# A change to a kernel

A Trainium2 kernel in raw Bass. Each change is traced through the code before it is run; then its result is given, and at the end why.

## The inputs

From the reference program:

~~~python
D_MODEL = 1024
BATCH = 1
SEQ = 1024
DEPTH = 2
CHUNK = 64
N_META = 16
S5_WIDTH = D_MODEL // 2
S5_GROUP = 16
S5_GROUPS = S5_WIDTH // S5_GROUP
S5_STATE = 64
S5_DT_MIN = 1e-3
S5_DT_MAX = 1e-1
DA_HEADS = 4
DA_HEAD_DIM = 64
DA_WIDTH = DA_HEADS * 2 * DA_HEAD_DIM
Q_BLOCK = 128
D_RNN = 1280
LRU_BLOCKS = 10
LRU_BLOCK_W = D_RNN // LRU_BLOCKS
CONV_WIDTH = 4
LRU_C = 8.0
N_GROUPS = 4
EXPERTS_PER_GROUP = 8
N_EXPERTS = N_GROUPS * EXPERTS_PER_GROUP
TOP_K_FINE = 2
D_EXPERT = 512
EXPERT_BLOCK = 128
ALPHA = (2 * DEPTH) ** 0.25
BETA = (8 * DEPTH) ** -0.25
LN_EPS = 1e-5
NEG_INF = -1e30
kernel_name = "hybrid_s5_diffattn_rglru_hmoe_block"
F32 = jnp.float32
~~~

The reference program's inputs, by name, type and shape:

~~~text
x: float32 [1, 1024, 1024]
meta: float32 [16, 1024]
l0_ln1_g: float32 [1024]
l0_ln1_b: float32 [1024]
l0_w_in: float32 [1024, 2048]
l0_s5_lambda_re: float32 [32, 64]
l0_s5_lambda_im: float32 [32, 64]
l0_s5_log_dt: float32 [32]
l0_s5_b_re: float32 [32, 64, 16]
l0_s5_b_im: float32 [32, 64, 16]
l0_s5_c_re: float32 [32, 16, 64]
l0_s5_c_im: float32 [32, 16, 64]
l0_s5_d: float32 [512]
l0_s5_w_glu: float32 [512, 512]
l0_s5_b_glu: float32 [512]
l0_da_lq1: float32 [64]
l0_da_lk1: float32 [64]
l0_da_lq2: float32 [64]
l0_da_lk2: float32 [64]
l0_da_subln_g: float32 [128]
l0_w_out: float32 [1024, 1024]
l0_ln2_g: float32 [1024]
l0_ln2_b: float32 [1024]
l0_moe_w_coarse: float32 [1024, 4]
l0_moe_b_coarse: float32 [4]
l0_moe_w_fine: float32 [4, 1024, 8]
l0_moe_b_fine: float32 [4, 8]
l0_moe_w_gate: float32 [32, 1024, 512]
l0_moe_w_up: float32 [32, 1024, 512]
l0_moe_w_down: float32 [32, 512, 1024]
l1_ln1_g: float32 [1024]
l1_ln1_b: float32 [1024]
l1_w_in: float32 [1024, 2560]
l1_conv_w: float32 [4, 1280]
l1_conv_b: float32 [1280]
l1_lru_w_a: float32 [10, 128, 128]
l1_lru_b_a: float32 [1280]
l1_lru_w_x: float32 [10, 128, 128]
l1_lru_b_x: float32 [1280]
l1_lru_lambda: float32 [1280]
l1_w_out: float32 [1280, 1024]
l1_ln2_g: float32 [1024]
l1_ln2_b: float32 [1024]
l1_moe_w_coarse: float32 [1024, 4]
l1_moe_b_coarse: float32 [4]
l1_moe_w_fine: float32 [4, 1024, 8]
l1_moe_b_fine: float32 [4, 8]
l1_moe_w_gate: float32 [32, 1024, 512]
l1_moe_w_up: float32 [32, 1024, 512]
l1_moe_w_down: float32 [32, 512, 1024]
~~~

## The kernel

This version passes the check below. Parts that the changes do not touch are left out, as marked.

~~~python
from contextlib import ExitStack
import numpy as np
import concourse.bass as bass
from concourse import mybir
P = 128
F32 = mybir.dt.float32
I32 = mybir.dt.int32
U32 = mybir.dt.uint32
ALU = mybir.AluOpType
ACT = mybir.ActivationFunctionType
AX_X = mybir.AxisListType.X
ds = bass.ds
D = 1024
KD = D // P
N_META = 16
SEQ = 1024
T = N_META + SEQ
TILES = [(0, N_META)] + [(N_META + P * i, P) for i in range(SEQ // P)]
NT = len(TILES)
# ... lines 20 to 25 left out
HEADS = 4
HEAD_DIM = 64
LAM_INIT = 0.2
NEG = -1e30
# ... lines 30 to 43 left out
class Place:
    def __init__(self, nc, start):
        self.nc, self.at = nc, start
    def __call__(self, name, shape, dt=F32):
        self.at = (self.at + 31) // 32 * 32
        t = self.nc.alloc_sbuf_tensor_at(name, [P] + shape, dt, offset=self.at)
        self.at += int(np.prod(shape)) * 4
        assert self.at <= self.nc.sbuf_usable_end, (name, self.at)
        return t
class Order:
    def __init__(self, eng, sem):
        self.eng, self.sem, self.base, self.k = eng, sem, 0, 0
    def __call__(self, ins, wait=True):
# ... lines 57 to 63 left out
        self.outer, self.per = self.base + self.k, per
# ... lines 65 to 70 left out
def make_constants(nc, K):
    made = K.sem("identity_made")
    with nc.Block() as block:
        @block.gpsimd
        def _(pool):
            pool.memset(K.ident[:], 0.0).then_inc(made, 1)
            pool.wait_ge(made, 1)
            pool.affine_select(out=K.ident[:], in_=K.ident[:], compare_op=ALU.not_equal, fill=1.0, base=0,
                               pattern=[[-1, P]], channel_multiplier=1).then_inc(made, 1)
            pool.wait_ge(made, 2)
def s5_and_projections(nc, K, A):
    yT, qT, kT, v_rows = K.yT, K.qT, K.kT, K.v_rows
# ... lines 83 to 93 left out
    at = Place(nc, K.free_loop)
    u = at("s5_u", [S5_PAIRS, STEPS])
    loop_at = at.at
    X = [[at(f"s5_x{b}{c}", [4, 2, WIN + 1]) for c in range(2)] for b in range(2)]
    tv, tg = ([at(f"s5_t{x}{i}", [2, 2, WIN]) for i in range(2)] for x in "vg")
    loop_end = at.at
    gate = Place(nc, loop_at)("glu_gate", [4, T])
    tokens = [Place(nc, loop_at + 16640 + 4096 * i)(f"v_tokens{i}", [KD, P]) for i in range(2)]
    CA, Mt = at("s5_ca", [S5_PAIRS, LEAP + 1, 2, 32]), at("s5_m", [S5_PAIRS, LEAP, 32])
    hT = at("hT", [KD, LEAP, STEPS])
# ... lines 104 to 109 stand in the diff
    c_rows = [pre(f"s5_c_rows{c}", [4, 2, 64]) for c in range(2)]
    small = {n: pre("s5_" + n, [S5_PAIRS]) for n in (
        "dt", "lr", "xr", "ph", "n", "r", "rc", "mag", "nr", "den", "b")}
    S = lambda n: small[n][:]
# ... lines 114 to 117 left out
    assert pre.at <= loop_end
    sem = lambda n: K.sem("s5_" + n)
    (cleared, small_loaded, b_loaded, c_loaded, bias_loaded, lam_rows_ready, lam_turned, lam_ready, dt_ready, x_ready, mag_ready,
     angle_ready, sin_ready, f_ready, x_turned, hT_low, hT_high, c_turned, ca_cleared, m_cleared, w_cleared, c_ready, ca_ready) = map(sem, (
        "cleared", "small_loaded", "b_loaded", "c_loaded", "bias_loaded", "lam_rows_ready", "lam_turned", "lam_ready", "dt_ready",
# ... lines 123 to 132 stand in the diff
    w_in = A["l0_w_in"].rearrange("(k p) c -> p k c", p=P)
    NC, N_U, N_QK = len(CHUNKS), S5_PAIRS, 2 * HEADS * LEAP
# ... lines 135 to 156 left out
    with ExitStack() as ctx:
        psum = lambda n: ctx.enter_context(nc.psum_tensor(n, [P, 512], F32))
        pa, py = [psum(f"s5_pa{i}") for i in range(2)], [psum(f"s5_py{i}") for i in range(2)]
        pb_all = ctx.enter_context(nc.psum_tensor("s5_pb", [P, 4, 512], F32))
        pb = [pb_all[:, i, :] for i in range(4)]
        block = ctx.enter_context(nc.Block())
        @block.sync
        def _(sp):
            for i in range(NT):
                src = meta if i == 0 else x[P * (i - 1):P * i, :]
                sp.dma_start(rows_of(i), src).then_inc(x_loaded[i], 16)
            sp.dma_start(ring[0][:], w_in[:, :, 0:512]).then_inc(w_loaded[0], 16)
            with nc.allow_non_contiguous_dma(reason="small parameters"):
                for t, n in ((b_re, "l0_s5_b_re"), (b_im, "l0_s5_b_im")):
                    sp.dma_start(t[:], A[n].rearrange("(s two) p h -> (two p) s h", two=2)).then_inc(b_loaded, 16)
                for c, n in enumerate(("l0_s5_c_re", "l0_s5_c_im")):
                    for two in range(2):
                        sp.dma_start(c_rows[c][:, :, two, :], A[n].rearrange("(t j) h p -> (j h) t p", j=8)).then_inc(c_loaded, 16)
                sp.dma_start(b_glu[:], A["l0_s5_b_glu"].rearrange("(t p) -> p t", p=P)).then_inc(bias_loaded, 16)
            sp.dma_start(ring[1][:], w_in[:, :, 512:1024]).then_inc(w_loaded[1], 16)
            sp.wait_ge(a_ready, N_U)
            sp.dma_start(ring[0][:], w_in[:, :, 1024:1536]).then_inc(w_loaded[2], 16)
            sp.wait_ge(a_ready, N_U + N_QK // 2)
# ... lines 180 to 185 stand in the diff
            pe.transpose(pa[0][:, 0:P], lam_rows[:], K.ident[:]).then_inc(lam_turned, 1)
            for i, (t0, m) in enumerate(TILES):
# ... lines 188 to 203 left out
            pe.wait_ge(lam_ready, 1)
# ... lines 205 to 305 left out
        def _(act):
# ... lines 307 to 328 left out
            def copy_c():
                act.wait_ge(c_turned, 1)
                act.wait_ge(ca_cleared, 1)
                for c in range(2):
                    for two in range(2):
                        rows = slice(64 * two, 64 * two + 64)
# ... lines 335 to 347 left out
            def lags(_):
                act.wait_ge(m_cleared, 1)
                for q in range(4):
                    act.wait_ge(lag_ready, q + 1)
                    lag = py[q % 2][:].rearrange("p (s d h) -> p s d h", s=4, d=LEAP)
                    for r in range(LEAP):
                        rows = slice(32 * r, 32 * r + 32)
# ... lines 355 to 390 left out
        def _(dve):
# ... lines 392 to 460 left out
            for two in range(2):
                rows = slice(64 * two, 64 * two + 64)
# ... lines 463 to 490 left out
            for st in range(S5_STEPS):
# ... lines 492 to 507 left out
                for w in range(2):
# ... lines 509 to 518 left out
                    if w == 0:
# ... lines 520 to 525 left out
                        do(tt(G[0][:, :, 1, 0], carry[:, 0, :], carry[:, 1, :], ALU.subtract), wait=False)
                        do(tt(G[1][:, :, 1, 0], carry[:, 2, :], carry[:, 3, :], ALU.add))
            def gather_tokens(i):
                t0, m = TILES[i]
                if i == 0:
                    dve.wait_ge(y_ready, 4 * LEAP)
                    dve.wait_ge(h_ready, S5_STEPS)
                if i >= 2:
                    dve.wait_ge(a_ready, N_U + N_QK + i - 1)
                dve.tensor_copy(tokens[i % 2][:, :, 0:m].rearrange("p k (c j) -> p k j c", j=LEAP), hT[:, :, :, t0 // LEAP:(t0 + m) // LEAP]).then_inc(tokens_ready, 1)
            for i in range(6):
                gather_tokens(i)
            for j, (o, c) in enumerate(CHUNKS):
                if 6 + j < NT:
                    gather_tokens(6 + j)
# ... lines 541 to 546 stand in the diff
            tt = pool.tensor_tensor
            pool.memset(CA[:], 0.0).then_inc(ca_cleared, 1)
            pool.memset(Mt[:], 0.0).then_inc(m_cleared, 1)
# ... lines 550 to 559 left out
            for two in range(2):
                rows = slice(64 * two, 64 * two + 64)
                tt(w_state[rows, 1, :, :, 16 * two:16 * two + 16], by_state(g1)[rows], by_state(g2)[rows], ALU.add).then_inc(w_im_ready, 1)
# ... lines 563 to 573 left out
            pool.sem_inc(ca_ready, 1)
            for st in range(S5_STEPS):
                b, p0 = (st // 2) % 2, 2 * (st % 2)
                G = [X[b][c][:, p0:p0 + 2, :, 0:WIN] for c in range(2)]
                cj, sj = (t[:, 2 * st:2 * st + 2, 0:WIN].unsqueeze(2).to_broadcast([P, 2, 2, WIN]) for t in (cs, sn))
                pool.wait_ge(g_ready, st + 1)
                do(tt(tg[0][:], G[1], sj, ALU.mult), wait=False)
                do(tt(tg[1][:], G[0], sj, ALU.mult))
                do(tt(G[0], G[0], cj, ALU.mult), wait=False)
                do(tt(G[1], G[1], cj, ALU.mult))
# ... lines 584 to 589 stand in the diff
    K.free_da = at.at
    PROBS, LAG = 3, 2
# ... lines 592 to 612 stand in the diff
    groups = [-(-(qi + 1) // PER) for _, qi in units]
    first_group = [sum(groups[:u]) for u in range(U + 1)]
    tails = [sum(qi == NT - 1 for _, qi in units[:u]) for u in range(U + 1)]
    with ExitStack() as ctx:
# ... lines 617 to 667 stand in the diff
                        for c in range(2):
# ... lines 669 to 674 stand in the diff
                n = first_group[u] + j
                if j == 0:
                    pe.wait_ge(w_ready, u + 1)
                if n:
                    pe.wait_ge((turned_a, turned_v)[(n - 1) % 2], (n - 1) // 2 + 1)
                for kt in range(PER * j, min(PER * j + PER, qi + 1)):
                    k0, kk = TILES[kt]
                    last = pe.transpose(tp[0:kk, kt % PER, 0:m], w[u % 2][0:m, k0:k0 + kk], K.ident[0:m, 0:m])
                last.then_inc(turned, 1)
            def weigh(u, j):
                hd, qi = units[u]
                m = TILES[qi][1]
                n = first_group[u] + j
# ... lines 688 to 695 stand in the diff
                if j == groups[u] - 1:
                    last.then_inc(o_ready, 1)
# ... lines 698 to 703 stand in the diff
                    if 0 <= u - LAG < U and j < groups[u - LAG]:
                        weigh(u - LAG, j)
            for i in range(NT):
                q0, m = TILES[i]
                pe.wait_ge(on_ready, i + 1)
                if i >= 2:
                    pe.wait_ge(oT_copied, i - 1)
                for h in range(HEADS):
                    last = pe.transpose(S[i % 2][:, P * h:P * h + m], o_sb[0:m, i, P * h:P * h + P], K.ident[0:m, 0:m])
                last.then_inc(oT_ready, 1)
        def copies(eng, op, u, parity, done):
            qi = units[u][1]
            m = TILES[qi][1]
            for j in range(groups[u]):
# ... lines 718 to 720 left out
                eng.wait_ge(turned, n + 1)
                if u >= 2:
                    eng.wait_ge(o_ready, u - 1)
                k0, k1 = PER * j, min(PER * j + PER, qi + 1)
                whole = [k for k in range(k0, k1) if TILES[k][1] == P]
                if k0 == 0:
                    ins = op(wT[u % 2][0:N_META, 0, 0:m], tp[0:N_META, 0, 0:m])
                    if not whole:
                        ins.then_inc(done, 1)
                if whole:
# ... lines 731 to 750 stand in the diff
                act.wait_ge(o_ready, u + 1)
                act.mul(o_sb[0:m, qi, P * hd:P * hd + P], po[0:m, :], r[0:m, u % 4, 0:1]).then_inc(o_copied, 1)
            for u in range(-1, U + LAG):
                if u + 1 < U:
                    exps(u + 1, 0)
                if 0 <= u - LAG + 1 < U:
                    copies(act, act.copy, u - LAG + 1, 0, turned_a)
                if u + 1 < U:
                    exps(u + 1, 1)
                if 0 <= u - LAG < U:
# ... lines 761 to 767 stand in the diff
                act.mul(K.daT[:, :, q0:q0 + m], S[i % 2][:, 0:512].rearrange("p (h q) -> p h q", h=HEADS)[:, :, 0:m], g[:, 0:1]).then_inc(oT_copied, 1)
        @block.vector
        def _(dve):
# ... lines 771 to 807 stand in the diff
                do(dve.reciprocal(ru, lu))
                do(dve.scalar_tensor_tensor(out=nl[0:m, u % 2:u % 2 + 1], in0=lu[:, 0:1], scalar=nlam[0:m, :], in1=ru[:, 1:2], op0=ALU.mult, op1=ALU.mult))
                if u >= 2:
                    dve.wait_ge(turned, first_group[u - 1])
                dve.scalar_tensor_tensor(out=w[u % 2][0:m, 0:n], in0=prob[1][0:m, 0:n], scalar=nl[0:m, u % 2:u % 2 + 1], in1=prob[0][0:m, 0:n],
                                         op0=ALU.mult, op1=ALU.add).then_inc(w_ready, 1)
            def square(u):
                hd, qi = units[u]
                m = TILES[qi][1]
                dve.wait_ge(o_copied, u + 1)
                if u >= 2:
                    dve.wait_ge(squared, u - 1)
                o = o_sb[0:m, qi, P * hd:P * hd + P]
                dve.tensor_tensor_reduce(sq[0:m, u % 2, :], o, o, 1.0, 0.0, ALU.mult, ALU.add, ss[0:m, qi, hd:hd + 1]).then_inc(squared, 1)
            for u in range(-1, U + LAG + 1):
# ... lines 823 to 828 stand in the diff
                    copies(dve, dve.tensor_copy, u - LAG + 1, 1, turned_v)
                if 0 <= u - LAG - 1 < U:
                    square(u - LAG - 1)
            dve.wait_ge(squared, U)
            dve.tensor_scalar(ss[:], ss[:], 1.0 / P, LN_EPS, ALU.mult, ALU.add).then_inc(ms_ready, 1)
            dve.wait_ge(sd_ready, 1)
            do(dve.reciprocal(rs[:], rs[:]))
            for i in range(NT):
                v = o_sb[:, i, :].rearrange("p (h e) -> p h e", h=HEADS)
                dve.tensor_tensor(v, v, bc(rs[:, i, :], P), ALU.mult).then_inc(on_ready, 1)
            dve.wait_ge(on_ready, NT)
def load_rows(eng, buf, source, i, sem):
    m = TILES[i][1]
    eng.dma_start(buf[0:m, :], source(i)).then_inc(sem, 16)
class Norm:
    def __init__(self, nc, K, name, at, first=0):
        self.K, self.nc, self.first = K, nc, first
        self.st, self.mv, self.ve, self.sd = (at(f"{name}_{n}", [w]) for n, w in (
            ("stats", 12), ("mean_var", 2), ("var_eps", 1), ("dev", 1)))
        self.rs = at(name + "_rec_dev", [2])
        self.gain, self.bias = at(name + "_gain", [D]), at(name + "_bias", [D])
        self.var_ready, self.dev_ready, self.scales_ready, self.gained, self.scaled, self.h_ready, self.params = (
            K.sem(f"{name}_{n}") for n in ("var_ready", "dev_ready", "scales_ready", "gained", "scaled", "h_ready", "params"))
# ... lines 852 to 854 left out
    def vector(self, dve, do, i, read=None):
# ... lines 856 to 891 left out
def load_w_out(sp, K, layer):
    w, loaded = K.w_out[layer], K.w_out_loaded[layer]
# ... lines 894 to 896 left out
class Projection:
    def __init__(self, nc, K, A, layer, slices, at, residual, first, po, pt, pl):
        L = f"l{layer}"
        self.nc, self.K, self.A, self.layer, self.slices, self.residual, self.first = nc, K, A, layer, slices, residual, first
        self.n = NT - first
        self.po, self.pt, self.pl = po, pt, pl
# ... lines 903 to 909 left out
        sem = lambda n: K.sem(f"{L}_out_{n}")
        self.w_out, self.w_loaded = K.w_out[layer], K.w_out_loaded[layer]
        self.r_loaded, self.res_loaded = sem("r_loaded"), [sem("res_loaded0"), sem("res_loaded1")]
        self.o_ready, self.z_done, self.order, self.turned, self.zT_ready, self.lg_ready, self.lg_done, self.consts, self.wg_ready, self.sums_ready = map(sem, (
            "o_ready", "z_done", "order", "turned", "zT_ready", "lg_ready", "lg_done", "consts", "wg_ready", "sums_ready"))
        self.stored = nc.alloc_semaphore(f"{L}_h1_stored")
        K.h1_stored = self.stored, 16 * self.n
    def short(self, j):
        return TILES[self.first + j][1] <= 32
    def sync(self, sp):
        A, L, K = self.A, f"l{self.layer}", self.K
# ... lines 921 to 937 left out
        A, L, wr, rb = self.A, f"l{self.layer}", self.wr, self.rb
        with self.nc.allow_non_contiguous_dma(reason="router weights"):
# ... lines 940 to 947 left out
    def tensor(self, pe, last_slice=None):
        K, ns, po, pt, pl, n, first = self.K, len(self.slices), self.po, self.pt, self.pl, self.n, self.first
# ... lines 950 to 1025 left out
    def vector(self, dve):
        K, norm, n, first = self.K, self.norm, self.n, self.first
        do = Order(dve, self.order)
        do(dve.memset(K.logits[:, 0, :], 0.0))
        def rows(j):
# ... lines 1031 to 1053 left out
        def logits(j):
            i = first + j
            m, rs = TILES[i][1], norm.rs[:, i % 2:i % 2 + 1]
# ... lines 1057 to 1085 left out
def project_and_norm(nc, K, A, layer, slices, at, residual):
    L = f"l{layer}"
    with ExitStack() as ctx:
        po = [[ctx.enter_context(nc.psum_tensor(f"{L}_po{b}{h}", [P, 512], F32)) for h in range(2)] for b in range(2)]
        pt = [ctx.enter_context(nc.psum_tensor(f"{L}_pt{h}", [P, 4, P], F32)) for h in range(2)]
        pl = [ctx.enter_context(nc.psum_tensor(f"{L}_pl{b}", [P, 512], F32)) for b in range(2)]
        project = Projection(nc, K, A, layer, slices, at, residual, 0, po, pt, pl)
        block = ctx.enter_context(nc.Block())
        @block.sync
        def _(sp):
            project.sync(sp)
        @block.tensor
        def _(pe):
            project.tensor(pe)
        @block.scalar
        def _(act):
            project.scalar(act)
        @block.vector
        def _(dve):
            project.vector(dve)
        @block.gpsimd
        def _(pool):
            project.gpsimd(pool)
HALF = 64
N_BIG, N_PAIRED = 6, 10
# ... lines 1111 to 1116 left out
FIRST_SMALL = FIRST_REST + PAIRS + PAIRS % 2
# ... lines 1118 to 1121 left out
UNITS, EARLY_UNITS, HEAD_UNITS = 10, 6, 5
# ... lines 1123 to 1125 left out
        self.kind, self.ranks, self.column, self.rows, self.x, self.at = kind, ranks, column, rows, x, at
        self.big = kind == "big"
def work_items():
# ... lines 1129 to 1131 left out
    small = lambda r: Item("half", [r], FIRST_SMALL + r - N_BIG - N_PAIRED, P, (FIRST_SMALL + r - N_BIG - N_PAIRED) // 2, HALF * (r % 2))
# ... lines 1133 to 1147 left out
        self.x_order, self.units, self.rounds, self.last = [], [], [], {}
# ... lines 1149 to 1175 left out
def expert_buffers(nc, K, layer):
    L = f"l{layer}"
    at = Place(nc, K.base)
    E = K.E = Kept(nc)
# ... lines 1180 to 1183 left out
    E.loaded = [nc.alloc_semaphore(f"{L}_unit_loaded{i}") for i in range(UNITS)]
# ... lines 1185 to 1199 left out
        at = Place(nc, start)
# ... lines 1201 to 1203 left out
        self.before, self.ones, self.valid, self.part = n("before", [P]), n("ones", [P]), n("valid", [NT]), n("part", [1])
# ... lines 1205 to 1210 left out
        kw = dict(allow_small_or_imprecise_dtypes=True)
# ... lines 1212 to 1241 left out
        do(stt(out=t1, in0=s30, scalar=-32.0, in1=t1, op0=ALU.mult, op1=ALU.add), wait=False)
# ... lines 1243 to 1246 left out
        do(tt(cap, t1, x, ALU.add), wait=False)
# ... lines 1248 to 1250 left out
        do(stt(out=y, in0=p, scalar=2.0 * HALF, in1=y, op0=ALU.mult, op1=ALU.add))
        do(stt(out=base0, in0=s16, scalar=float(HALF * (FIRST_SMALL - N_BIG - N_PAIRED - step)), in1=y, op0=ALU.mult, op1=ALU.add))
        do(ts(y, p, -float(FIRST_TWIN), 0.0, ALU.add, ALU.max))
        do(stt(out=base0, in0=y, scalar=-32.0, in1=base0, op0=ALU.mult, op1=ALU.add), wait=False)
        do(ts(z, p, 32.0, float(HALF * FIRST_REST - 32 * N_BIG - HALF * SHARED_REST - 32), ALU.mult, ALU.add))
        do(tt(z, z, s6, ALU.mult))
        do(stt(out=z, in0=s1, scalar=float(HALF * (SHARED_REST - OWN_REST)), in1=z, op0=ALU.mult, op1=ALU.add))
        do(stt(out=z, in0=s2, scalar=32.0, in1=z, op0=ALU.mult, op1=ALU.add))
# ... lines 1259 to 1262 left out
def route(nc, K, layer):
    L = f"l{layer}"
    expert_buffers(nc, K, layer)
    C = K.route_constants
    at = Place(nc, C.free)
# ... lines 1268 to 1270 left out
    top = [n("top1", [NT]), n("top2", [NT])]
# ... lines 1272 to 1283 left out
    sem = lambda x: K.sem(f"{L}_rt_{x}")
# ... lines 1285 to 1294 left out
        block = ctx.enter_context(nc.Block())
# ... lines 1296 to 1298 left out
        def _(sp):
            sp.wait_ge(ranked, 1)
            for u, (r, kind) in enumerate(work_items().units[:HEAD_UNITS]):
                load_unit(sp, K.E, u, kind, rank_register(sp, K, r), K.E.loaded[u])
            sp.wait_ge(*K.h1_stored)
        @block.scalar
        def _(act):
            act.wait_ge(exp_in, 1)
            act.activation(dif[:], dif[:], ACT.Exp).then_inc(exp_done, 1)
            act.wait_ge(exp_in, 2)
            act.activation(e2[:], e2[:], ACT.Exp).then_inc(exp_done, 1)
        @block.tensor
        def _(pe):
            pe.wait_ge(m_ready, 1)
            by_expert = Ms[:].rearrange("p e i -> p (e i)")
            for i in range(NT):
                last = pe.matmul(p_count[0:NE, 0:NE], Ms[:, :, i], C.ones[:, 0:NE], start=i == 0, stop=i == NT - 1)
            last.then_inc(count_ready, 1)
            pe.matmul(p_total[:, 0:NT * NE], C.ones[:], by_expert, start=True, stop=True).then_inc(cum_ready, 1)
            pe.matmul(p_before[:, 0:NT * NE], C.before[:], by_expert, start=True, stop=True).then_inc(cum_ready, 1)
            pe.wait_ge(q_ready, 1)
            pe.transpose(p_q[0:NE, 0:NE], Q[0:NE, :], K.ident[0:NE, 0:NE]).then_inc(q_turned, 1)
            pe.matmul(p_expert[:, 0:NE], C.expert[0:NE, :], Q[0:NE, :], start=True, stop=True).then_inc(q_turned, 1)
            pe.wait_ge(qt_ready, 1)
            for j in range(C.TABLES):
                last = pe.matmul(p_tables[:, NE * j:NE * j + NE], C.tables[0:NE, j, :], QT[0:NE, :], start=True, stop=True)
            last.then_inc(tables_ready, 1)
            pe.wait_ge(over_ready, 1)
            pe.matmul(p_q[:, 0:NOVER], ovb[0:NOVER, :], K.ident[0:NOVER, 0:NOVER], start=True, stop=True).then_inc(over_turned, 1)
            for k in range(2):
                pe.wait_ge(r_ready, k + 1)
                for i in range(NT):
                    last = pe.matmul(ptab[:].rearrange("p a b -> p (a b)"), Pm[k][:, i, :], R[k][:, i, :, :].rearrange("p a b -> p (a b)"),
                                     start=k == 0 and i == 0, stop=k == 1 and i == NT - 1)
                last.then_inc(r_used, 1)
# ... lines 1334 to 1434 left out
def experts_and_combine(nc, K, A, layer):
    L = f"l{layer}"
    E = K.E
    at = Place(nc, E.free)
    n = lambda name, shape, dt=F32: at(f"{L}_ex_{name}", shape, dt)
    K.ex = ex = {}
# ... lines 1441 to 1455 left out
    sem = lambda x: K.sem(f"{L}_main_{x}")
    pair = lambda x: [sem(x + "0"), sem(x + "1")]
    gathered, scattered = map(pair, ("gathered", "scattered"))
    x_turned, xT_a, xT_v, g_ready, u_ready, silu_done, hid_done, h_turned, hT_ready, ya_ready, yv_ready, y_a, y_v, paced = map(sem, (
        "x_turned", "xT_a", "xT_v", "g_ready", "u_ready", "silu_done", "hid_done", "h_turned", "hT_ready", "ya_ready", "yv_ready",
        "y_a", "y_v", "paced"))
# ... lines 1462 to 1465 left out
        px, py = [psum(f"px{i}", [P, 4, P]) for i in range(2)], [psum(f"py{i}", [P, 512]) for i in range(2)]
# ... lines 1467 to 1469 left out
        block = ctx.enter_context(nc.Block())
        @block.sync
        def _(sp):
            for u in range(HEAD_UNITS, 3 * NE):
                r, kind = W.units[u]
                e = rank_register(sp, K, r)
                if u == HEAD_UNITS:
                    sp.wait_ge(gathered[0], 16)
                if u >= UNITS:
                    r_was, kind_was = W.units[u - UNITS]
                    i = W.last[r_was]
                    if kind_was == GATE:
                        sp.wait_ge(g_ready, i + 1)
                    elif kind_was == UP:
                        sp.wait_ge(u_ready, i + 1)
                    elif by_dve[i]:
                        sp.wait_ge(yv_ready, dves[i + 1])
                    else:
                        sp.wait_ge(ya_ready, acts[i + 1])
                load_unit(sp, E, u, kind, e, E.loaded[u % UNITS])
            sp.wait_ge(ya_ready, acts[N])
            sp.wait_ge(yv_ready, dves[N])
            over.sync(sp)
            combine.sync(sp)
# ... lines 1494 to 1639 left out
        def _(act):
            copy_x(act, act.copy, 0, 0, xT_a)
            for m, r in enumerate(rounds):
                i, d = r.i, r.down
                if r.kind == GATE:
                    act.wait_ge(g_ready, i + 1)
                    if i >= 3:
                        act.wait_ge(hid_done, i - 2)
                    act.activation(sil[i % 3][:, 0:width(i)], pgu[m % 3][:, 0:width(i)], ACT.Silu).then_inc(silu_done, 1)
                for xn in r.xs:
                    copy_x(act, act.copy, 0, xn, xT_a)
                if d is not None and by_act[d]:
                    act.wait_ge(ya_ready, acts[d + 1])
                    if d >= 2:
                        act.wait_ge(scattered[d % 2], 16 * (d // 2))
                    act.mul(yb[d % 2][:, 0:512], py[0][:], gate_of(d)).then_inc(y_a, 1)
            over.scalar(act)
            combine.scalar(act)
        @block.vector
        def _(dve):
            for i in range(2):
                dve.memset(xb[i][:], 0.0).then_inc(xb_cleared, 1)
            copy_x(dve, dve.tensor_copy, 1, 0, xT_v)
            for m, r in enumerate(rounds):
                i, d = r.i, r.down
                if r.kind == UP:
                    dve.wait_ge(u_ready, i + 1)
                    dve.wait_ge(silu_done, i + 1)
                    if i >= 2:
                        dve.wait_ge(h_turned, i - 1)
                    dve.tensor_tensor(hid[i % 2][:, 0:width(i)], sil[i % 3][:, 0:width(i)], pgu[m % 3][:, 0:width(i)], ALU.mult).then_inc(hid_done, 1)
                if r.turn is not None:
                    dve.wait_ge(h_turned, r.turn + 1)
                    chunks = 4 if items[r.turn].big else 2
                    dve.tensor_copy(hT[:, 0:chunks, :], ph[:, 0:chunks, :]).then_inc(hT_ready, 1)
                for xn in r.xs:
                    copy_x(dve, dve.tensor_copy, 1, xn, xT_v)
                if d is not None and by_dve[d]:
                    dve.wait_ge(yv_ready, dves[d + 1])
                    if d >= 2:
                        dve.wait_ge(scattered[d % 2], 16 * (d // 2))
                    at_ = 512 if items[d].big else 0
                    dve.tensor_scalar(yb[d % 2][:, at_:at_ + 512], py[1][:], gate_of(d), None, ALU.mult).then_inc(y_v, 1)
            over.vector(dve)
            combine.vector(dve)
class OverBlocks:
    def __init__(self, nc, K, layer, ex, banks, at):
        L = f"l{layer}"
        self.K, self.E, self.ex = K, K.E, ex
        n = lambda name, shape, dt=F32: at(f"{L}_ov_{name}", shape, dt)
        self.gi, self.ri, self.gate_col = ([n(f"{x}{i}", [1], d) for i in range(2)] for x, d in (("gi", U32), ("ri", U32), ("gate_col", F32)))
        sem = lambda x: K.sem(f"{L}_over_{x}")
        pair = lambda x: [sem(x + "0"), sem(x + "1")]
        self.loaded = [pair(x) for x in ("g_loaded", "u_loaded", "d_loaded")]
# ... lines 1694 to 1698 left out
        self.pg, self.pu, self.ph, self.py, self.px = banks
# ... lines 1700 to 1727 left out
        K, xb, yb = self.K, self.ex["xb"], self.ex["yb"]
# ... lines 1729 to 1747 left out
        K, E, xb, xT, hid, hT = self.K, self.E, self.ex["xb"], self.ex["xT"], self.ex["hid"], self.ex["hT"]
        pg, pu, ph, py, px = self.pg, self.pu, self.ph, self.py, self.px
# ... lines 1750 to 1798 left out
class Combining:
    BUFFERS = 4
    def __init__(self, nc, K, A, layer, rows_done, ps, pt):
        L = f"l{layer}"
        self.K, self.A, self.L, self.last_layer = K, A, L, layer == DEPTH - 1
        self.first = 1 if self.last_layer else 0
        self.n = NT - self.first
        at = Place(nc, K.base)
        K.hT = None if self.last_layer else at("h2T", [KD, T])
# ... lines 1808 to 1810 left out
        sem = lambda n: K.sem(f"{L}_cb_{n}")
        self.rows_done = rows_done
        self.loaded = [sem(f"loaded{i}") for i in range(self.BUFFERS)]
        self.y_summed, self.z_done, self.order, self.turned, self.hT_ready, self.stored = map(sem, (
            "y_summed", "z_done", "order", "turned", "hT_ready", "stored"))
        self.ps, self.pt = ps, pt
    def sync(self, sp):
        K, B, norm = self.K, self.BUFFERS, self.norm
# ... lines 1819 to 1845 left out
        K, norm, first, n = self.K, self.norm, self.first, self.n
        do = Order(dve, self.order)
# ... lines 1848 to 1865 left out
        K, n, first, B = self.K, self.n, self.first, self.BUFFERS
# ... lines 1867 to 1898 left out
class RgLru:
    def __init__(self, nc, K, A):
        at = Place(nc, K.free_hT)
        self.A = A
# ... lines 1903 to 1913 left out
        self.loaded, self.w_loaded = nc.alloc_semaphore("lru_loaded"), [nc.alloc_semaphore(f"lru_w_loaded{i}") for i in range(2)]
# ... lines 1915 to 1917 left out
        with self.nc.allow_non_contiguous_dma(reason="columns of a block"):
# ... lines 1919 to 1923 left out
        with self.nc.allow_non_contiguous_dma(reason="parameters by channel"):
# ... lines 1925 to 1928 left out
def rglru_and_project(nc, K, A):
# ... lines 1930 to 1934 left out
    sem = lambda n: K.sem("lru_" + n)
    w_loaded = R.w_loaded
    (order, z_exp, z_in, rec_ready, rec_copied, gate_ready, gelu_done, xc_ready, ga_ready, sig_done, at_done, v_ready, s_done, y_done) = map(sem, (
        "order", "z_exp", "z_in", "rec_ready", "rec_copied", "gate_ready", "gelu_done", "xc_ready", "ga_ready", "sig_done",
        "at_done", "v_ready", "s_done", "y_done"))
    NC, NG = len(CHUNKS), len(GATE_CHUNKS)
    rows1 = lambda i: K.h2_dram[TILES[i][0]:TILES[i][0] + TILES[i][1], :]
    with ExitStack() as ctx:
        bank = lambda name: ctx.enter_context(nc.psum_tensor(f"lru_{name}", [P, 512], F32))
# ... lines 1944 to 1948 left out
        block = ctx.enter_context(nc.Block())
        @block.sync
        def _(sp):
            load_w_out(sp, K, 1)
            with sp.Fori(1, NB // 2) as i:
                for par in range(2):
                    sp.wait_ge(gate_ready, (2 * i + par - 1) * NG)
                    R.load_weights(sp, 2 * i + par, par)
            sp.wait_ge(gate_ready, NG * NB)
            project.sync(sp)
# ... lines 1959 to 1983 left out
        def _(pe):
            with pe.Fori(0, NB // 2) as i:
                for par in range(2):
                    products(pe, i, 2 * i + par, par)
            pe.wait_ge(rec_copied, 1 + NC * NB)
            project.tensor(pe, (y_done, 1 + NB))
# ... lines 1990 to 2008 left out
        def _(act):
            for counted in (rec_copied, gelu_done, sig_done):
                act.sem_inc(counted, 1)
            act.wait_ge(z_in, 1)
            act.activation(m1[:], m1[:], ACT.Exp, scale=-1.0).then_inc(z_exp, 1)
            with act.Fori(0, NB // 2) as i:
                for par in range(2):
                    acts(act, 2 * i + par, par)
            project.scalar(act)
# ... lines 2018 to 2040 left out
        def _(dve):
# ... lines 2042 to 2072 left out
        def _(pool):
            pool.wait_ge(gate_ready, NG * NB)
            project.gpsimd(pool)
# ... lines 2076 to 2083 left out
class Kept:
    def __init__(self, nc):
        self.nc, self.sems = nc, []
    def sem(self, name):
# ... lines 2088 to 2093 left out
def hybrid_block_kernel(nc, A, out):
    K = Kept(nc)
    K.A = A
    K.out = out.rearrange("a b d -> (a b) d")
    scratch = lambda n, rows: nc.dram_tensor(n, [rows, D], F32, kind="Internal").ap()
    K.h1_dram, K.h2_dram, K.y_dram = scratch("h1_rows", T), scratch("h2_rows", T), scratch("expert_rows", 2 * T)
    at = Place(nc, nc.sbuf_base)
    K.ident, K.logits = at("ident", [P]), at("logits", [NT, 36])
    K.tok_idx, K.half_row, K.gates = at("tok_idx", [NCOL], U32), at("half_row", [NCOL], U32), at("gates", [NCOL])
    K.x_idx, K.big_row, K.big_gate = at("x_idx", [MAIN // 2], U32), at("big_row", [N_BIG], U32), at("big_gate", [N_BIG])
    K.rank_expert, K.over = at("rank_expert", [NE], I32), at("over", [NOVER + 1], I32)
    K.base = at.at
    K.route_constants = RouteConstants(nc, K.base + EARLY_UNITS * KD * F * 4)
    H_BYTES = NT * D * 4
# ... lines 2108 to 2113 stand in the diff
    at = Place(nc, K.base)
    K.yT = at("yT", [4, T])
# ... lines 2116 to 2121 stand in the diff
    K.end_phase()
    attention(nc, K, A)
# ... lines 2124 to 2126 left out
    slices = [K.yT[:, k, :] for k in range(4)] + [K.daT[:, k, :] for k in range(HEADS)]
# ... lines 2128 to 2153 left out
~~~

## The check

Each version is built for the chip and then run in the instruction-level simulator with its race detector on. The run must end, and the outputs must be finite and agree with the reference within bounds. A version can fail by a data race, a semaphore race, a deadlock, NaN or inf, wrong values, a read of memory that it has not written, or a refusal by the build. The simulator fills memory that was never written with NaN and refuses most reads of bytes that still belong to an earlier tile. The race detector takes semaphore waits and drains, with what follows from them, as order. Queue order serves between TensorE's matmuls and transposes, except in the row-tile case below; on another engine it does not order a compute instruction's write after an earlier compute instruction's read, whatever the distance. It also counts as data races, when nothing orders them, two engines on one PSUM bank and 32-partition quadrant, reads included; two matmuls from different row tiles of one tiling mode into one bank and quadrant; and two Pool instructions in which different Q7 cores both read or both write the same 16 partitions, the cores being counted from each operand's start partition. A wait on an engine's compute instruction covers its earlier compute instructions. Most reads of SBUF or PSUM bytes last written under another tensor's name are refused, padding included.

## Change 1, to the kernel above

~~~diff
--- before.py
+++ after.py
@@ -104,6 +104,7 @@
     ring = [at(f"w_in{i}", [KD, 512]) for i in range(2)]
     w_glu, b_glu = ring[0], at("b_glu", [4])
     m4, carry, dd = at("s5_m4", [S5_PAIRS]), at("s5_carry", [4, 2]), at("s5_dd", [S5_PAIRS, 32])
+    assert at.at <= K.late_at
     pre = Place(nc, loop_at)
     lam_rows, lam, dt2 = pre("s5_lam_rows", [P]), pre("s5_lam", [P]), pre("s5_dt2", [2])
     b_re, b_im = pre("s5_bre", [S5_PAIRS, 16]), pre("s5_bim", [S5_PAIRS, 16])
@@ -123,10 +124,10 @@
         "x_ready", "mag_ready", "angle_ready", "sin_ready", "f_ready", "x_turned", "hT_low", "hT_high", "c_turned", "ca_cleared",
         "m_cleared", "w_cleared", "c_ready", "ca_ready"))
     (a_ready, a_copied, w_re_ready, w_im_ready, w_turned, w_copied, dd_ready, lag_ready, lag_copied, bu_ready, bu_used, g_ready,
-     h_ready, y_ready, y_copied, glu_ready, sig_done, out_done, tokens_ready, dve_order, pool_order) = map(sem, (
+     h_ready, y_ready, y_copied, glu_ready, sig_done, out_done, tokens_ready, dve_order, pool_order, lq_loaded, dots_done, hide_made) = map(sem, (
         "a_ready", "a_copied", "w_re_ready", "w_im_ready", "w_turned", "w_copied", "dd_ready", "lag_ready", "lag_copied",
         "bu_ready", "bu_used", "g_ready", "h_ready", "y_ready", "y_copied", "glu_ready", "sig_done", "out_done", "tokens_ready", "dve_order",
-        "pool_order"))
+        "pool_order", "lq_loaded", "dots_done", "hide_made"))
     x_loaded = [sem(f"x_loaded{i}") for i in range(NT)]
     w_loaded = [sem(f"w_loaded{i}") for i in range(5)]
     x, meta = A["x"].rearrange("a b d -> (a b) d"), A["meta"]
@@ -180,6 +181,10 @@
             sp.dma_start(ring[1][:], w_in[:, :, 1536:2048]).then_inc(w_loaded[3], 16)
             sp.wait_ge(a_ready, N_U + N_QK)
             sp.dma_start(w_glu[:, 0:4, :], A["l0_s5_w_glu"].rearrange("(k p) c -> p k c", p=P)).then_inc(w_loaded[4], 16)
+            with nc.allow_non_contiguous_dma(reason="small parameters"):
+                for i, n in enumerate(("lq1", "lk1", "lq2", "lk2")):
+                    sp.dma_start(K.lq[i][:], A["l0_da_" + n].rearrange("(a d) -> a d", a=1).to_broadcast([P, HEAD_DIM])).then_inc(lq_loaded, 16)
+                sp.dma_start(K.subln[:], A["l0_da_subln_g"].rearrange("(p a) -> p a", a=1)).then_inc(lq_loaded, 16)
         @block.tensor
         def _(pe):
             pe.wait_ge(lam_rows_ready, 1)
@@ -541,6 +546,12 @@
                 dve.wait_ge(sig_done, 4 * (j + 1))
                 tt(yT[:, :, o:o + c], yT[:, :, o:o + c], gate[:, :, o:o + c], ALU.mult).then_inc(out_done, 1)
             dve.wait_ge(out_done, NC)
+            dve.wait_ge(lq_loaded, 80)
+            dve.tensor_tensor_reduce(K.lprod[:], K.lq[0][:], K.lq[1][:], 1.0, 0.0, ALU.mult, ALU.add, K.ldot[:, 0:1]).then_inc(dots_done, 1)
+            dve.wait_ge(dots_done, 1)
+            dve.tensor_tensor_reduce(K.lprod[:], K.lq[2][:], K.lq[3][:], 1.0, 0.0, ALU.mult, ALU.add, K.ldot[:, 1:2]).then_inc(dots_done, 1)
+            dve.tensor_scalar(K.subln[:], K.subln[:], 1.0 - LAM_INIT, None, ALU.mult).then_inc(dots_done, 1)
+            dve.wait_ge(dots_done, 3)
         @block.gpsimd
         def _(pool):
             do = Order(pool, pool_order)
@@ -584,6 +595,12 @@
                 do(tt(G[0], G[0], tg[0][:], ALU.subtract), wait=False)
                 do(tt(G[1], G[1], tg[1][:], ALU.add))
                 pool.sem_inc(h_ready, 1)
+            pool.memset(K.hide[:], 0.0).then_inc(hide_made, 1)
+            pool.memset(K.ones[:], 1.0).then_inc(hide_made, 1)
+            pool.wait_ge(hide_made, 2)
+            for c in range(2):
+                pool.memset(K.hide[64 * c:64 * c + 1, 0:64], -NEG).then_inc(hide_made, 1)
+            pool.wait_ge(hide_made, 4)
 def attention(nc, K, A):
     at, top = Place(nc, K.free_loop), Place(nc, K.h_at)
     K.daT = at("daT", [HEADS, T])
@@ -592,21 +609,21 @@
     probs = [[at(f"prob{b}{c}", [T]) for c in range(2)] for b in range(PROBS)]
     w = [top(f"w_rows{i}", [T]) for i in range(2)]
     wT = [at(f"w_cols{i}", [NT, P]) for i in range(2)]
-    tail_sb, mx2 = at("scores_tail_sb", [2, N_META]), at("row_min2", [2])
+    tail_sb, tail_mn, main_mn = at("scores_meta", [HEADS, 2, N_META]), at("row_min_meta", [2 * HEADS]), at("row_min_main", [1])
     l2 = at("row_sum2", [2, 2, 2])
     mn, l, r, nl = at("row_min", [4]), at("row_sum", [PROBS, 2]), at("row_rec", [4, 2]), at("row_nl", [2])
-    hide, ones = at("hide", [P]), at("ones64", [64])
-    lq = [at(f"lq{i}", [HEAD_DIM]) for i in range(4)]
-    ldot, lexp, nlam, prod = at("ldot", [2]), at("lexp", [2]), at("nlam", [1]), at("lprod", [HEAD_DIM])
-    sq, ss, rs, g = at("o_sq", [2, P]), at("o_ss", [NT, HEADS]), at("o_rs", [NT, HEADS]), at("subln", [1])
+    hide, ones, ldot, g = K.hide, K.ones, K.ldot, K.subln
+    lexp, nlam = at("lexp", [2]), at("nlam", [1])
+    sq, ss, rs = at("o_sq", [2, P]), at("o_ss", [NT, HEADS]), at("o_rs", [NT, HEADS])
     assert at.at <= K.w_out0_at
     o_sb = top("o_rows", [NT, 512])
+    assert top.at <= K.late_at
     sem = lambda n: K.sem("da_" + n)
-    (loaded, hide_made, lam_ready, lexp_done, s_ready, mn_ready, exp_done, w_ready, turned, turned_a, turned_v, o_ready, o_copied,
+    (lexp_done, s_ready, mn_ready, exp_done, w_ready, turned, turned_a, turned_v, o_ready, o_copied,
      squared, dve_order, tail_done, tail_made) = map(sem, (
-        "loaded", "hide_made", "lam_ready", "lexp_done", "s_ready", "mn_ready", "exp_done", "w_ready", "turned", "turned_a",
+        "lexp_done", "s_ready", "mn_ready", "exp_done", "w_ready", "turned", "turned_a",
         "turned_v", "o_ready", "o_copied", "squared", "dve_order", "tail_done", "tail_made"))
-    ms_ready, sd_ready, on_ready, oT_ready, oT_copied, g_ready = map(sem, ("ms_ready", "sd_ready", "on_ready", "oT_ready", "oT_copied", "g_ready"))
+    ms_ready, sd_ready, on_ready, oT_ready, oT_copied = map(sem, ("ms_ready", "sd_ready", "on_ready", "oT_ready", "oT_copied"))
     WIDE, PER = 1024, 4
     units = [(hd, qi) for hd in range(HEADS - 1) for qi in range(NT)] + [(HEADS - 1, qi) for qi in reversed(range(NT))]
     U = len(units)
@@ -617,51 +634,30 @@
         S = [ctx.enter_context(nc.psum_tensor(f"scores{i}", [P, WIDE], F32)) for i in range(3)]
         tp = ctx.enter_context(nc.psum_tensor("turned_w", [P, PER, P], F32))
         out_bank = ctx.enter_context(nc.psum_tensor("weighed", [P, 512], F32))
-        po, tail = out_bank[:, 0:P], out_bank[:, P:P + 2 * N_META].rearrange("p (c n) -> p c n", c=2)
+        po, tail = out_bank[:, 0:P], [b.rearrange("p (h n) -> p h n", h=HEADS) for b in (out_bank[:, P:P + HEADS * N_META], tp[:, 0, 0:HEADS * N_META])]
         block = ctx.enter_context(nc.Block())
         @block.sync
         def _(sp):
-            with nc.allow_non_contiguous_dma(reason="small parameters"):
-                for i, n in enumerate(("lq1", "lk1", "lq2", "lk2")):
-                    sp.dma_start(lq[i][:], A["l0_da_" + n].rearrange("(a d) -> a d", a=1).to_broadcast([P, HEAD_DIM])).then_inc(loaded, 16)
-                sp.dma_start(g[:], A["l0_da_subln_g"].rearrange("(p a) -> p a", a=1)).then_inc(loaded, 16)
             load_w_out(sp, K, 0)
-        @block.gpsimd
-        def _(pool):
-            pool.memset(hide[:], 0.0).then_inc(hide_made, 1)
-            pool.memset(ones[:], 1.0).then_inc(hide_made, 1)
-            pool.wait_ge(hide_made, 2)
-            for c in range(2):
-                pool.memset(hide[64 * c:64 * c + 1, 0:64], -NEG).then_inc(hide_made, 1)
-            pool.wait_ge(hide_made, 4)
+        rows = [slice(64 * c, 64 * c + 64) for c in range(2)]
         def cuts(u):
             q0, m = TILES[units[u][1]]
             n = q0 + m
-            ends = list(range(0, n, 512)) + [n]
-            return q0, m, n, list(zip(ends, ends[1:]))
+            skip = N_META if n > WIDE else 0
+            return q0, m, n, skip
         @block.tensor
         def _(pe):
-            pe.wait_ge(hide_made, 4)
             def scores(u):
                 hd, qi = units[u]
-                q0, m, n, parts = cuts(u)
+                q0, m, n, skip = cuts(u)
                 if u:
                     pe.wait_ge(exp_done, 2 * u - 1)
-                if n > WIDE and u > LAG + 1:
-                    pe.wait_ge(o_copied, u - LAG - 1)
-                rows = [slice(64 * c, 64 * c + 64) for c in range(2)]
-                if n > WIDE:
+                ends = list(range(0, n - skip, 512)) + [n - skip]
+                for a, b in reversed(list(zip(ends, ends[1:]))):
+                    place = lambda c, a, b: S[(2 * u + c) % 3][0:m, a:b]
+                    lo = max(a, n - skip - 64) if qi else b
                     for c in range(2):
-                        pe.matmul(tail[0:m, c, :], K.qT[rows[c], hd, q0:q0 + m], K.kT[rows[c], hd, WIDE:n], start=True, stop=False)
-                        pe.matmul(tail[0:m, c, :], hide[rows[c], 0:m], ones[rows[c], 0:n - WIDE], start=False, stop=True).then_inc(tail_made, 1)
-                        pe.wait_ge(tail_made, 2 * tails[u] + c + 1)
-                for a, b in reversed(parts):
-                    if a >= WIDE:
-                        continue
-                    place = lambda c, a, b: S[(2 * u + c) % 3][0:m, a:b]
-                    lo = max(a, n - 64) if qi else b
-                    for c in range(2):
-                        last = pe.matmul(place(c, a, b), K.qT[rows[c], hd, q0:q0 + m], K.kT[rows[c], hd, a:b], start=True, stop=lo >= b)
+                        last = pe.matmul(place(c, a, b), K.qT[rows[c], hd, q0:q0 + m], K.kT[rows[c], hd, skip + a:skip + b], start=True, stop=lo >= b)
                         if lo >= b and a == 0:
                             last.then_inc(s_ready, 1)
                     if lo < b:
@@ -669,6 +665,11 @@
                             last = pe.matmul(place(c, lo, b), hide[rows[c], 0:m], ones[rows[c], 0:b - lo], start=False, stop=True)
                             if a == 0:
                                 last.then_inc(s_ready, 1)
+            def meta_scores():
+                q0, m = TILES[NT - 1]
+                for hd in range(HEADS):
+                    for c in range(2):
+                        pe.matmul(tail[c][0:m, hd, :], K.qT[rows[c], hd, q0:q0 + m], K.kT[rows[c], hd, 0:N_META], start=True, stop=True).then_inc(tail_made, 1)
             def turn(u, j):
                 hd, qi = units[u]
                 q0, m = TILES[qi]
@@ -688,8 +689,8 @@
                 pe.wait_ge((turned_a, turned_v)[n % 2], n // 2 + 1)
                 if j == 0 and u:
                     pe.wait_ge(o_copied, u)
-                if j == 0 and tails[min(u + LAG + 2, U)]:
-                    pe.wait_ge(tail_done, tails[min(u + LAG + 2, U)])
+                if j == 0 and u == 0:
+                    pe.wait_ge(tail_done, 1)
                 for kt in range(PER * j, min(PER * j + PER, qi + 1)):
                     kk = TILES[kt][1]
                     last = pe.matmul(po[0:m, :], wT[u % 2][0:kk, kt, 0:m], K.v_rows[0:kk, kt, P * hd:P * hd + P], start=kt == 0, stop=kt == qi)
@@ -698,6 +699,8 @@
             for u in range(-1, U + LAG):
                 if u + 1 < U:
                     scores(u + 1)
+                if u == -1:
+                    meta_scores()
                 for j in range(max(groups)):
                     if 0 <= u - LAG + 1 < U and j < groups[u - LAG + 1]:
                         turn(u - LAG + 1, j)
@@ -731,20 +734,20 @@
                     op(wT[u % 2][:, whole[0]:k1, 0:m], tp[:, whole[0] - k0:k1 - k0, 0:m]).then_inc(done, 1)
         @block.scalar
         def _(act):
-            act.wait_ge(lam_ready, 2)
             act.activation(lexp[:], ldot[:], ACT.Exp).then_inc(lexp_done, 1)
             def exps(u, c):
-                q0, m, n, _ = cuts(u)
+                q0, m, n, skip = cuts(u)
                 x = 2 * u + c
                 if u >= PROBS and c == 0:
                     act.wait_ge(w_ready, u - PROBS + 1)
                 act.wait_ge(mn_ready, x + 1)
                 s, prob, kw = S[x % 3], probs[u % PROBS][c], dict(bias=mn[0:m, x % 4:x % 4 + 1], scale=-1.0)
-                if n <= WIDE:
+                if not skip:
                     act.activation(prob[0:m, 0:n], s[0:m, 0:n], ACT.Exp, accum_out=l[0:m, u % PROBS, c:c + 1], **kw).then_inc(exp_done, 1)
                 else:
-                    act.activation(prob[0:m, 0:WIDE], s[0:m, :], ACT.Exp, accum_out=l2[0:m, tails[u] % 2, c, 0:1], **kw)
-                    act.activation(prob[0:m, WIDE:n], tail_sb[0:m, c, :], ACT.Exp, accum_out=l2[0:m, tails[u] % 2, c, 1:2], **kw).then_inc(exp_done, 1)
+                    hd = units[u][0]
+                    act.activation(prob[0:m, 0:skip], tail_sb[0:m, hd, c, :], ACT.Exp, accum_out=l2[0:m, tails[u] % 2, c, 0:1], **kw)
+                    act.activation(prob[0:m, skip:n], s[0:m, 0:n - skip], ACT.Exp, accum_out=l2[0:m, tails[u] % 2, c, 1:2], **kw).then_inc(exp_done, 1)
             def out(u):
                 hd, qi = units[u]
                 m = TILES[qi][1]
@@ -761,7 +764,6 @@
                     out(u - LAG)
             act.wait_ge(ms_ready, 1)
             act.activation(rs[:], ss[:], ACT.Sqrt).then_inc(sd_ready, 1)
-            act.wait_ge(g_ready, 1)
             for i in range(NT):
                 q0, m = TILES[i]
                 act.wait_ge(oT_ready, i + 1)
@@ -771,37 +773,36 @@
             do = Order(dve, dve_order)
             do(dve.memset(ss[:], 0.0), wait=False)
             do(dve.memset(o_sb[:, 0, :], 0.0))
-            dve.wait_ge(loaded, 80)
-            dve.tensor_tensor_reduce(prod[:], lq[0][:], lq[1][:], 1.0, 0.0, ALU.mult, ALU.add, ldot[:, 0:1]).then_inc(lam_ready, 1)
-            dve.wait_ge(lam_ready, 1)
-            dve.tensor_tensor_reduce(prod[:], lq[2][:], lq[3][:], 1.0, 0.0, ALU.mult, ALU.add, ldot[:, 1:2]).then_inc(lam_ready, 1)
-            dve.tensor_scalar(g[:], g[:], 1.0 - LAM_INIT, None, ALU.mult).then_inc(g_ready, 1)
-            dve.wait_ge(lexp_done, 1)
-            do(dve.tensor_tensor(nlam[:], lexp[:, 1:2], lexp[:, 0:1], ALU.subtract))
-            do(dve.tensor_scalar(nlam[:], nlam[:], -LAM_INIT, None, ALU.add))
+            def meta_minima():
+                dve.wait_ge(tail_made, 2 * HEADS)
+                do(dve.tensor_copy(tail_sb[:, :, 0, :], tail[0]), wait=False)
+                do(dve.tensor_copy(tail_sb[:, :, 1, :], tail[1]))
+                do(dve.tensor_reduce(tail_mn[:], tail_sb[:].rearrange("p h c n -> p (h c) n"), AX_X, ALU.min), wait=False)
+                dve.sem_inc(tail_done, 1)
+            def difference():
+                dve.wait_ge(lexp_done, 1)
+                do(dve.tensor_tensor(nlam[:], lexp[:, 1:2], lexp[:, 0:1], ALU.subtract))
+                do(dve.tensor_scalar(nlam[:], nlam[:], -LAM_INIT, None, ALU.add))
             def minimum(u, c):
-                q0, m, n, _ = cuts(u)
+                q0, m, n, skip = cuts(u)
                 x = 2 * u + c
                 s = S[x % 3]
                 dve.wait_ge(s_ready, x + 1)
                 if x >= 4:
                     dve.wait_ge(exp_done, x - 3)
-                if n <= WIDE:
-                    dve.tensor_reduce(mn[0:m, x % 4:x % 4 + 1], s[0:m, 0:n], AX_X, ALU.min).then_inc(mn_ready, 1)
+                lowest = mn[0:m, x % 4:x % 4 + 1]
+                if not skip:
+                    dve.tensor_reduce(lowest, s[0:m, 0:n], AX_X, ALU.min).then_inc(mn_ready, 1)
                 else:
-                    if c == 0:
-                        dve.wait_ge(w_ready, max(u - 1, 0))
-                        dve.tensor_copy(tail_sb[0:m, :, :], tail[0:m, :, :]).then_inc(tail_done, 1)
-                        dve.wait_ge(tail_done, tails[u] + 1)
-                    do(dve.tensor_reduce(mx2[0:m, 0:1], s[0:m, :], AX_X, ALU.min), wait=False)
-                    do(dve.tensor_reduce(mx2[0:m, 1:2], tail_sb[0:m, c, :], AX_X, ALU.min))
-                    dve.tensor_reduce(mn[0:m, x % 4:x % 4 + 1], mx2[0:m, :], AX_X, ALU.min).then_inc(mn_ready, 1)
+                    y = 2 * units[u][0] + c
+                    do(dve.tensor_reduce(main_mn[0:m, :], s[0:m, 0:n - skip], AX_X, ALU.min))
+                    dve.tensor_tensor(lowest, main_mn[0:m, :], tail_mn[0:m, y:y + 1], ALU.min).then_inc(mn_ready, 1)
                     dve.wait_ge(mn_ready, x + 1)
             def combine(u):
-                q0, m, n, _ = cuts(u)
+                q0, m, n, skip = cuts(u)
                 dve.wait_ge(exp_done, 2 * u + 2)
                 prob, lu, ru = probs[u % PROBS], l[0:m, u % PROBS, :], r[0:m, u % 4, :]
-                if n > WIDE:
+                if skip:
                     do(dve.tensor_reduce(lu, l2[0:m, tails[u] % 2, :, :], AX_X, ALU.add))
                 if u >= 4:
                     dve.wait_ge(o_copied, u - 3)
@@ -823,6 +824,9 @@
                 if u + 1 < U:
                     minimum(u + 1, 0)
                     minimum(u + 1, 1)
+                if u == -1:
+                    meta_minima()
+                    difference()
                 if 0 <= u < U:
                     combine(u)
                 if 0 <= u - LAG + 1 < U:
@@ -2108,6 +2112,7 @@
     K.h_at = (nc.sbuf_usable_end - H_BYTES) // 32 * 32
     K.H = nc.alloc_sbuf_tensor_at("H", [P, NT, D], F32, offset=K.h_at)
     W_BYTES = [KD * D * 4, NB * D * 4]
+    K.late_at = nc.sbuf_usable_end - 2624
     K.w_out0_at, K.w_out1_at = ((K.h_at - w) // 32 * 32 for w in W_BYTES)
     K.w_out = [Place(nc, K.w_out0_at)("w_out0", [KD, D]), Place(nc, K.w_out1_at)("w_out1", [NB, D])]
     K.w_out_loaded = [nc.alloc_semaphore(f"w_out{i}_loaded") for i in range(2)]
@@ -2116,6 +2121,9 @@
     K.free_yT = at.at
     K.qT, K.kT, K.v_rows = at("qT", [HEADS, T]), at("kT", [HEADS, T]), at("v_rows", [NT, 512])
     K.free_loop = at.at
+    late = Place(nc, K.late_at)
+    K.lq, K.lprod, K.ldot = [late(f"lq{i}", [HEAD_DIM]) for i in range(4)], late("lprod", [HEAD_DIM]), late("ldot", [2])
+    K.subln, K.hide, K.ones = late("subln", [1]), late("hide", [P]), late("ones64", [64])
     make_constants(nc, K)
     K.end_phase()
     s5_and_projections(nc, K, A)
~~~

### Trace

1. Hunks in order.
 - s5 buffers: an assert `at.at <= K.late_at`.
 - s5 semaphores: `lq_loaded`, `dots_done`, `hide_made`.
 - s5 sync: five parameter DMAs into `K.lq` and `K.subln`, 80 in all on `lq_loaded`.
 - s5 vector: two dot products into `K.ldot`, scaling of `K.subln`.
 - s5 gpsimd: four memsets of `K.hide` and `K.ones`.
 - Attention buffers: `tail_sb` becomes [4,2,16], `tail_mn` [8], `main_mn` [1]; the moved names come from `K`.
 - Attention PSUM: `tail` is a list, one half in `out_bank` columns 128 to 191, one in `tp[:, 0, 0:64]`.
 - `cuts` returns `skip`; `scores` works on keys from `skip` on; `meta_scores` makes the 16 meta columns of every head once.
 - `weigh`, `exps`, `minimum`, `combine` and the vector preamble follow.
 - Top level: `K.late_at` and the late tensors.

2. Space at the top. Late sizes: four `lq` of 256 make 1024, `lprod` ends at 1280, `ldot` at 1288, `subln` takes 1312 to 1316, `hide` 1344 to 1856, `ones64` 1856 to 2112. Up to 31 bytes of rounding gives 2143, below 2624. In attention `top` holds 2 x 4160 + 9 x 2048 = 26752 bytes of H's 36864, and 36864 - 2624 = 34240, so that assert holds. Attention's `at` loses about 2.3 KB and gains under 0.5 KB, so the `w_out0_at` assert loosens. For s5 the printed buffers from `free_loop` (taking LEAP 4, STEPS 260, WIN 130 and 16 pairs) come to about 138,600 bytes, after 68,352 for yT, qT, kT and v_rows. With a base of a few KB this lies near 210,000 against roughly 212,992 - 2624 = 210,368. The base sizes and usable end are not printed, so that total cannot be closed; it remains the main build risk.

3. Earlier tenants of the late bytes. Do s5 buffers outside `at` reach them, for example the x rows behind `rows_of`? Those lines are left out. The DMAs issue after `sp.wait_ge(a_ready, N_U + N_QK)`, when PE has consumed the turned x rows. The pool memsets come after the last `pool.wait_ge(g_ready, st + 1)`, late in the phase. Each late tensor is fully written under its own name before use.

4. s5 vector tail. `dve.wait_ge(lq_loaded, 80)` is the full count of five DMAs, so sharing one semaphore is safe. The first reduction increments `dots_done` to 1 and is waited for before the second rewrites `lprod`. The third instruction touches only `subln`. `dve.wait_ge(dots_done, 3)` ends the block with all landed. ACT's `lexp` read of `ldot` has lost `lam_ready`; the Block boundary now orders it, as it orders `ident` between `make_constants` and the s5 transposes, with the writer's own final wait in front.

5. s5 pool tail. Could a memset starting at partition 64 be counted as core 0 writing what core 4 wrote? `pool.wait_ge(hide_made, 2)` stands between the full memset and the one-row ones, and those two touch different partitions, 0 and 64. `hide_made` reaches 4 and is waited for, and the Block boundary behind that wait replaces PE's removed wait.

6. PSUM row tiles in `meta_scores`. c=0 contracts partitions 0 to 63, c=1 partitions 64 to 127: two row tiles. The Trainium skill's PSUM page says different row tiles may not be in one bank at once. Here c=0 always targets `out_bank` and c=1 always `tp`, two separate banks, so the pair never meets. Four groups per bank each use start and stop in a single matmul; a later start clears bits, not data, per the same page, so earlier heads' columns keep their values. Banks: 3 x 2 + 1 + 1 = 8.

7. Who next writes these two banks? `turn(0,0)` writes `tp` at loop u=1 after `pe.wait_ge(w_ready, 1)`. DVE's `combine(0)` makes that increment after `meta_minima`, where the second copy is a waiting `do`. So the copy has finished. `weigh(0)` waits `tail_done` 1. Is `dve.sem_inc(tail_done, 1)` early, since the reduce before it is unwaited? It may fire before the reduce ends, but the reduce reads SBUF `tail_sb`; the PSUM reads were already waited for. That closes it for PSUM.

8. Unwaited `tail_mn`. Its reduce is `wait=False`; the next `do` calls in `difference` wait on the same order semaphore, and a wait covers earlier DVE instructions. Its first reader is unit 8. ACT's reads of `tail_sb` follow `mn_ready`, which DVE raises later still.

9. Scores by hand. Unit 0: n=16, ends 0,16, lo=16, s_ready raised on both c. Unit 4: n=528, parts (512,528) and (0,512); lo is 512 and 464, s_ready on the hide matmuls of the last part. Unit 8: n=1040, skip=16, parts (512,1024) and (0,512) of keys shifted by 16; lo=960 masks keys 976 to 1039, the last 64, for the first 64 queries. For part (0,512) lo=960 is past b, so stop is true and s_ready is raised once per c. Meta keys 0 to 15 are visible to every query, so no mask is owed there. Buffers rotate as before behind `exp_done, 2 * u - 1`.

10. Softmax at unit 8. `y = 2 * hd + c` matches the `(h c)` order of `tail_mn`. `main_mn` is waited for, then the two-input minimum writes `mn`; `dve.wait_ge(mn_ready, x + 1)` frees `main_mn` for the next use. ACT writes prob 0:16 from `tail_sb` and 16:1040 from S 0:1024, in key order, matching `w` and v_rows tiles. `l2` parity goes 0,1,0,1 at units 8, 17, 26, 27; adjacent 26 and 27 differ, and ACT's `w_ready` wait of 25 at unit 27 covers unit 17.

11. Progress. PE runs scores(0) and meta_scores without a wait; DVE does both minima, then waits `tail_made` 8, which PE has queued; ACT issues `lexp` first, so `lexp_done` comes. scores(1) needs `exp_done` 1, which needs `mn_ready` 1, raised before meta_minima. No cycle. The removed `o_copied` and per-unit `tail_done` waits guarded a tail region that is now written only once.

12. Operands: copies from PSUM have one PSUM input, the minimum has two SBUF inputs starting at partition 0, and the merged view `(h c)` is contiguous. `g_ready` is replaced by `dots_done` and the block end.

13. Weighing: no fault follows from the printed lines. The riskiest new access is the meta half in `tp`; `pe.wait_ge(w_ready, u + 1)` in `turn` closes it. What remains is the unseen s5 space behind the new assert and any unseen s5 buffer at the top. The forecast is a pass.

Verdict before the run: it passes the check (chance of passing: 84 in 100).

### Result

The version passed the check. It also gave the right result on a Trainium2 chip.

## Why change 1 passed

A near version failed with a data race:

~~~text
PsumBankConflict: PSUM bank conflict (core 0): PE WRITE(weighed) and the earlier PE WRITE(weighed) both use PSUM bank 7, partitions 0-31, and nothing orders them: the earlier instruction is PE instruction #1444 and engine PE is only synchronized with PE instructions through #1441. PSUM collision: two Tensor Engine matmuls from different row tiles (stationary operands at SBUF partitions 0 and 64, tiling mode 64x128) write the same PSUM bank quadrant (partitions 0-127 and 0-127) without ordering. The PE array runs different row tiles of one tiling mode concurrently; on trn2 this is NRT error 1004 (PSUM_COLLISION) at 4 or more fp32 columns per matmul and silently wrong sums at 1-2 columns.
[cut]
~~~

From that version to this one:

~~~diff
--- before.py
+++ after.py
@@ -635,5 +635,5 @@
         tp = ctx.enter_context(nc.psum_tensor("turned_w", [P, PER, P], F32))
         out_bank = ctx.enter_context(nc.psum_tensor("weighed", [P, 512], F32))
-        po, tail = out_bank[:, 0:P], out_bank[:, P:2 * P].rearrange("p (h c n) -> p h c n", h=HEADS, c=2)
+        po, tail = out_bank[:, 0:P], [b.rearrange("p (h n) -> p h n", h=HEADS) for b in (out_bank[:, P:P + HEADS * N_META], tp[:, 0, 0:HEADS * N_META])]
         block = ctx.enter_context(nc.Block())
         @block.sync
@@ -670,5 +670,5 @@
                 for hd in range(HEADS):
                     for c in range(2):
-                        pe.matmul(tail[0:m, hd, c, :], K.qT[rows[c], hd, q0:q0 + m], K.kT[rows[c], hd, 0:N_META], start=True, stop=True).then_inc(tail_made, 1)
+                        pe.matmul(tail[c][0:m, hd, :], K.qT[rows[c], hd, q0:q0 + m], K.kT[rows[c], hd, 0:N_META], start=True, stop=True).then_inc(tail_made, 1)
             def turn(u, j):
                 hd, qi = units[u]
@@ -776,5 +776,6 @@
             def meta_minima():
                 dve.wait_ge(tail_made, 2 * HEADS)
-                do(dve.tensor_copy(tail_sb[:], tail))
+                do(dve.tensor_copy(tail_sb[:, :, 0, :], tail[0]), wait=False)
+                do(dve.tensor_copy(tail_sb[:, :, 1, :], tail[1]))
                 do(dve.tensor_reduce(tail_mn[:], tail_sb[:].rearrange("p h c n -> p (h c) n"), AX_X, ALU.min), wait=False)
                 dve.sem_inc(tail_done, 1)
~~~

The easiest place to break is `meta_scores`. Its inner loop alternates `rows[0]` and `rows[1]`, so neighbouring matmuls contract over partitions 0–63 and 64–127. These are two row tiles, and no wait stands between them. The starting kernel separated such a pair with `pe.wait_ge(tail_made, 2 * tails[u] + c + 1)`, which the change removes.

The Trainium skill's PSUM page states the rule: different row tiles may not access one bank at the same time, and software must keep them apart. The near version put both halves in `out_bank[:, P:2 * P]`. Its message reports exactly this: two PE writes to `weighed`, bank 7, from stationary partitions 0 and 64, the earlier of them being PE instruction #1444, while PE was synchronized with its own instructions only through #1441. The pair is likely two neighbouring trips of the `c` loop.

Here `tail` is a list, and `tail[c][0:m, hd, :]` sends c=0 to `out_bank` and c=1 to `tp`, two separate PSUM tensors. All four heads of one `c` share a row tile, so TensorE queue order serves within each bank.

Borrowing `tp` is safe. `turn(0, 0)` waits for `w_ready` 1, which `combine(0)` raises after both copies of `meta_minima`, and `weigh(0, 0)` waits for `tail_done` 1.

The trace in hindsight. The forecast was right. Step 6 decided it, through the split of the row tiles over two banks; step 7 closed the later reuse of both.

One false step: step 2 says attention "gains under 0.5 KB". `tail_sb` is 4 × 2 × 16 × 4 = 512 bytes, `tail_mn` 32 and `main_mn` 4, so 548 bytes, set against a loss whose 2.3 KB already counts the old `tail_sb` and `mx2`. The buffer still shrinks overall.

Step 2's s5 total rested on unprinted base sizes and an unprinted usable end; step 3 rested on left-out lines about who last used the top bytes. The pass settles both for this build: the space asserts held and no refused read or race appeared. The chip gave the right result as well.

To carry over. When a change gathers matmuls that contract over partitions 0–63 and 64–127 and drops the wait between them, check that the two row tiles write different PSUM banks, and that the next writer of each borrowed bank waits for the copy out.
